# A change to a kernel

A Trainium2 kernel in raw Bass. Each change is traced through the code before it is run; then its result is given, and at the end why.

## The inputs

From the reference program:

~~~python
D_MODEL = 1024
BATCH = 1
SEQ = 512
DEPTH = 2
CTX_LEN = 256
GRID_W = 64
D_MIX = D_MODEL
ML_HEADS = 4
ML_DV = D_MIX // (2 * ML_HEADS)
ML_DK = ML_DV // 2
ML_CHUNK = 64
CONV_W = 5
NA_HEADS = 8
NA_DH = (D_MIX - ML_HEADS * ML_DV) // NA_HEADS
NA_WIN_H = 8
NA_WIN_W = 16
NA_QB = 16
NA_BAND_W = 2 * NA_WIN_W
ROPE_BASE = 10000.0
PEER_HEADS = 8
PEER_NKEYS = 128
PEER_EXPERTS = PEER_NKEYS * PEER_NKEYS
PEER_TOPK = 16
PEER_DKEY = 256
PEER_TB = 128
N_MOD = 6
ML_QK_W = 2 * ML_HEADS * ML_DK
ML_V_W = ML_HEADS * ML_DV
ML_G_W = 4 * ML_HEADS
NA_W = NA_HEADS * NA_DH
D_IN = ML_QK_W + 2 * ML_V_W + ML_G_W + 3 * NA_W
DEEPNORM_ALPHA = (2.0 * DEPTH) ** 0.25
DEEPNORM_BETA = (8.0 * DEPTH) ** -0.25
LN_EPS = 1e-5
kernel_name = 'hybrid_mlstm_natten_peer_dit'
_drawn_inputs = setup_inputs
def setup_inputs(seed: int = 0) -> dict:
    key = jax.random.key(seed)
    ks = jax.random.split(key, 20)
    f32 = jnp.float32
    def nrm(k, shape, scale):
        return scale * jax.random.normal(k, shape, f32)
    L = DEPTH
    gate_base = jnp.repeat(jnp.array([0.0, 3.0, 0.0, 3.0], f32), ML_HEADS)
    return {
        'x': nrm(ks[0], (BATCH, SEQ, D_MODEL), 1.0),
        'c': nrm(ks[1], (BATCH, D_MODEL), 1.0),
        'ctx': nrm(ks[2], (BATCH, CTX_LEN, D_MODEL), 1.0),
        'c_ctx': nrm(ks[3], (D_MODEL,), 1.0),
        'ada_w': nrm(ks[4], (L, D_MODEL, N_MOD * D_MODEL), D_MODEL ** -0.5),
        'ada_b': nrm(ks[5], (L, N_MOD * D_MODEL), 0.02),
        'w_in': nrm(ks[6], (L, D_MODEL, D_IN), D_MODEL ** -0.5),
        'b_gate': gate_base + nrm(ks[7], (L, ML_G_W), 0.1),
        'conv_w': nrm(ks[8], (L, CONV_W, ML_QK_W), CONV_W ** -0.5),
        'ml_norm_w': 1.0 + nrm(ks[9], (L, ML_V_W), 0.1),
        'na_rpb': nrm(ks[10], (L, NA_HEADS, 2 * NA_WIN_H - 1, 2 * NA_WIN_W - 1), 0.1),
        'w_out': nrm(ks[11], (L, D_MIX, D_MODEL), DEEPNORM_BETA * D_MIX ** -0.5),
        'ln1_w': 1.0 + nrm(ks[12], (L, D_MODEL), 0.1),
        'ln1_b': nrm(ks[13], (L, D_MODEL), 0.02),
        'peer_wq': nrm(ks[14], (L, D_MODEL, PEER_HEADS * PEER_DKEY), D_MODEL ** -0.5),
        'peer_keys': nrm(ks[15], (L, PEER_HEADS, 2, PEER_NKEYS, PEER_DKEY // 2), (PEER_DKEY // 2) ** -0.5),
        'peer_up': nrm(ks[16], (L, PEER_EXPERTS, D_MODEL), D_MODEL ** -0.5),
        'peer_down': nrm(ks[17], (L, PEER_EXPERTS, D_MODEL), DEEPNORM_BETA),
        'ln2_w': 1.0 + nrm(ks[18], (L, D_MODEL), 0.1),
        'ln2_b': nrm(ks[19], (L, D_MODEL), 0.02),
    }
def setup_inputs(seed=0):
    import zlib
    import numpy as np
    out = dict(_drawn_inputs(seed))
    spreads = {}
    factors = {'na_rpb': 4.967}
    for name, (base, spread) in spreads.items():
        noise = np.random.default_rng([zlib.crc32(name.encode()), seed]).standard_normal(out[name].shape)
        drawn = base * np.exp(spread * noise) if base else spread * noise
        out[name] = jnp.asarray(drawn.astype(out[name].dtype))
    for name, factor in factors.items():
        out[name] = (out[name] * factor).astype(out[name].dtype)
    return out
~~~

## The kernel

This version passes the check below. Parts that the changes do not touch are left out, as marked.

~~~python
import itertools
from contextlib import ExitStack
import numpy as np
import concourse.bass as bass
from concourse import mybir
F32 = mybir.dt.float32
U32 = mybir.dt.uint32
BF16 = mybir.dt.bfloat16
ALU = mybir.AluOpType
ACT = mybir.ActivationFunctionType
AX = mybir.AxisListType
P = 128
D = 1024
KD = D // P
L = 2
CTX, SEQ = 256, 512
NT, NCT = (CTX + SEQ) // P, CTX // P
T = CTX + SEQ
GRID_W = 64
ROWS = SEQ // GRID_W
MLH, DV, DK = 4, 128, 64
NAH, DH = 8, 64
QB, BAND, WIN = 16, 32, 16
NBAND = GRID_W // QB
BAND_LO = [min(max(b * QB - WIN // 2, 0), GRID_W - BAND) for b in range(NBAND)]
LOC = ROWS * BAND
N_MOD = 6
SH1, SC1, G1, SH2, SC2, G2 = range(N_MOD)
D_IN = 3088
COL_ML, COL_V, COL_O, COL_G, COL_NQ, COL_NK, COL_NV = 0, 512, 1024, 1536, 1552, 2064, 2576
PH, NKEY, TOPK = 8, 128, 16
NEXP = NKEY * NKEY
ALPHA = (2.0 * L) ** 0.25
EPS = 1e-5
# ... lines 35 to 41 stand in the diff
ADA_GROUP = 4 * 512
ADA_GROUPS = L * N_MOD * D // ADA_GROUP
ADA_PER_LAYER = ADA_GROUPS // L
ADA_FIRST_JOB = 17
ADA_STRIDE = KD + 1
def ada_vectors(i):
    return [(2 * i + g // 2, g % 2) for g in range(4)]
def ada_after_job(n):
    m = n - ADA_FIRST_JOB
    group, k = 1 + m // ADA_STRIDE, m % ADA_STRIDE
    return (group, k) if m >= 0 and group < ADA_GROUPS and k < KD else None
def ada_closed_after(n):
    m = n - ADA_FIRST_JOB
    return 1 + m // ADA_STRIDE if m >= 0 and m % ADA_STRIDE == KD - 1 and 1 + m // ADA_STRIDE < ADA_GROUPS else None
C_ID, C_ROT, C_TRI, C_IOTA, C_KEEP, C_MASK, C_COS, C_SIN, C_END = 0, 128, 256, 512, 528, 528, 1552, 2064, 2576
def shape_constants():
    c = np.zeros((P, C_END), np.float32)
    p = np.arange(P)
    c[:, C_ID:C_ID + P] = np.eye(P)
    for m in range(P):
        if m % DK < DK // 2:
            c[m + DK // 2, C_ROT + m] = -1.0
        else:
            c[m - DK // 2, C_ROT + m] = 1.0
    c[:, C_TRI:C_TRI + P] = np.where(p[:, None] <= p[None, :], 0.0, MASKED)
    c[:, C_TRI + P:C_TRI + 2 * P] = np.where(p[:, None] >= p[None, :], 0.0, MASKED)
    c[:, C_IOTA:C_IOTA + TOPK] = np.arange(TOPK)
    for b in range(NBAND):
        q = b * QB + p % QB
        lo = np.clip(q - WIN // 2, 0, GRID_W - WIN)
        k = BAND_LO[b] + np.arange(BAND)
        ok = (k[None] >= lo[:, None]) & (k[None] < lo[:, None] + WIN)
        c[:, C_MASK + b * LOC:C_MASK + (b + 1) * LOC] = np.tile(np.where(ok, 0.0, MASKED), (1, ROWS))
    pos, nf = np.arange(SEQ), DK // 4
    inv = np.float32(10000.0) ** (-np.arange(nf, dtype=np.float32) / nf)
    ang = np.concatenate([(pos // GRID_W)[:, None] * inv, (pos % GRID_W)[:, None] * inv], -1).astype(np.float32)
    c[:, C_COS:C_COS + SEQ] = np.cos(ang).T[p % (DK // 2)]
    c[:, C_SIN:C_SIN + SEQ] = np.sin(ang).T[p % (DK // 2)]
    return c
class Chain:
    def __init__(self, eng, sem, token=None):
        self.eng, self.sem, self.token, self.n = eng, sem, token, 0
    def link(self, ins):
        self.n += 1
        ins.then_inc(self.sem, 1)
        self.eng.wait_ge(self.sem, self.n)
        return ins
    def restart(self):
        self.eng.sem_inc(self.token, 1)
        self.eng.sem_clear(self.sem)
        self.n = 0
def proj_jobs(l):
    jobs = []
    if l:
        jobs += [("T", k, "c", "va"[k % 2]) for k in range(KD)]
        for g in range(2):
            jobs += [("G", g, "x", "a"), ("G", g, "c", "a")]
        jobs += [("M", 2, "c", "a"), ("M", 3, "c", "a")] + [("V", t, "c", "va"[t % 2]) for t in range(NCT)]
        jobs += [("R", 0, "x", "v"), ("R", 1, "x", "v"), ("K", 0, "c", "a"), ("K", 1, "c", "a"),
                 ("X", 0, "x", "v"), ("K", 2, "c", "a"), ("R", 2, "x", "v"), ("K", 3, "c", "a"), ("R", 3, "x", "v")]
    else:
        for k in range(KD):
            jobs += [("T", k, "x", "v"), ("T", k, "c", "a")]
        for g in range(2):
            jobs += [("G", g, "x", "a"), ("G", g, "c", "a")]
        def ml(c):
            return [("M", c, "x", "a"), ("M", c, "c", "a")]
        jobs += ml(0) + ml(1) + [("X", 0, "x", "v")] + ml(2) + [("R", 0, "x", "v")] + ml(3) + [("R", 1, "x", "v")]
        for kind in "QK":
            for c in range(4):
                jobs += [(kind, c, "x", "va"[c % 2]), (kind, c, "c", "av"[c % 2])]
                if kind == "Q" and c < 2:
                    jobs.append(("R", 2 + c, "x", "v"))
        for t in range(NT):
            jobs.append(("V", t, "x", "va"[t % 2]))
        for t in range(NT):
            jobs.append(("O", t, "x", "a"))
    for t in range(NCT) if l else list(range(NCT, NT)) + list(range(NCT)):
        jobs.append(("B", t, "x", "v" if l else "va"[t % 2]))
    return jobs
def value_jobs(jobs):
    return sum(j[0] == "B" for j in jobs)
def chunk_order(l):
    return [("M", 2), ("M", 3)] + [("K", c) for c in range(4)] if l else [(kind, c) for kind in "MQK" for c in range(4)]
def before_mixing(l):
    return "R" if l else "O"
SECTIONS = (COL_NQ, COL_NK, COL_O, COL_NV, COL_V, COL_ML)
BANDS_SECTION = SECTIONS.index(COL_NV)
SLICES = 4
PIECES = 4
CTX_AT = NT - NCT
SCORE_PLAN = {(CTX_AT - 1, 5): ((0,), 5, 13), (CTX_AT - 1, 6): ((1, 2), 0, 16), (CTX_AT - 1, 7): ((3, 4), 0, 16),
              (CTX_AT, 0): ((5, 6, 7), 0, 14), (CTX_AT, 1): ((8, 9, 10), 2, 16), (CTX_AT, 2): ((11, 12, 13), 0, 16),
              (CTX_AT, 3): ((14, 15), 0, 8)}
SCORE_SLOTS = 5
LAST_TURN_AT = 14
TURN_X = (CTX_AT, 3, 8)
FIRST_AHEAD = (CTX_AT, 4, 2)
AHEAD_TWO = (5, 12)
SECTION_GAP = 2
def slot_number(t, h, k):
    return (t * PH + h) * TOPK + k
def scores_in_slot(t, h, k):
    if (t, h) not in SCORE_PLAN:
        return []
    heads, a, b = SCORE_PLAN[t, h]
    m = len(heads) * KD
    return [(heads[x // KD], x % KD) for x in range(m * (k - a) // (b - a), m * (k + 1 - a) // (b - a))] if a <= k < b else []
def scores_kept_after():
    out = {}
    for t, h in SCORE_PLAN:
        for k in range(TOPK):
            for n, kk in scores_in_slot(t, h, k):
                if kk == KD - 1:
                    out.setdefault(slot_number(t, h, k) + 1, []).append(n)
    return out
def ahead_plan():
    at, kept = {}, {}
    free = [n for n in range(slot_number(*FIRST_AHEAD), NT * PH * TOPK) for _ in range(1 + (n % TOPK in AHEAD_TWO))]
    for x in range(len(SECTIONS)):
        for y in range(KD * PIECES):
            end = free.pop(0)
            at.setdefault(end, []).append((x, y // PIECES, y % PIECES))
        if x < len(SECTIONS) - 1:
            for a in range(PIECES):
                kept[end + 1 + a] = (x, a)
            free = [n for n in free if n > end + SECTION_GAP]
    return at, kept
ACCUMULATORS = ((0, 1), (6, 7))
def tile_at(l, n):
    return (n + NCT) % NT
def mix_at(l, t):
    return (t - NCT) % NT if l < L - 1 else t
KEEP_LOW = 5376
STATES = NT - 1
def scan_tile(d, n):
    return n if d == 0 else (NCT - 1 - n if n < NCT else NT - 1 - (n - NCT))
def scan_place(d, t):
    return [scan_tile(d, n) for n in range(NT)].index(t)
def inter_slot(l, d, t):
    if l:
        return t - NCT
    if d == 1 and t < NCT:
        return 0 if t == 0 else None
    return t - 1 if t else None
def inter_slots(l, d):
    return sorted((inter_slot(l, d, t), t) for t in range(NCT if l else 0, NT) if inter_slot(l, d, t) is not None)
TURN_TILES = tuple(sorted(range(NT), key=lambda t: min(scan_place(d, t) for d in range(2))))
SETTLE_AT = ((10, 12, 14), (10, 12), (10, 11, 13))
MODULATE_AT = (11, 14)
MODULATE_EARLY = (1, 3)
SQRT_AT = 14
TURN_UNIT, TURN_AT, TURNED_AT = 4, 6, 13
KEY_AT = 5
DIAGS = 4
FOLDS = 4 * PH
FOLD_AT = (1, 3, 5, 7)
FOLD_EVAC_AT = (3, 5, 7, 9)
LATE_KEY_AT = 11
def attention_pairs(l):
    return [(b, c) for b in range(NBAND + (NCT if l < L - 1 else 0)) for c in range(NAH // 2)]
JOB_SLOTS = 4
OUT_BANK = (6, 7)
def mlstm_tile_at(p, lag, tiles):
    k = p - lag
    return k if 0 <= k < tiles else None
def turn_items(l):
    pairs, tiles, items = len(attention_pairs(l)), NT - (0 if l < L - 1 else NCT), []
    for p in range(pairs + 1):
        if p >= 1:
            items += [("job", 2 * (p - 1)), ("job", 2 * (p - 1) + 1)]
        if mlstm_tile_at(p, 2, tiles) is not None:
            items.append(("tile", mlstm_tile_at(p, 2, tiles)))
    return items
BAND_DMAS = NBAND * (P // BAND)
def last_job(jobs, kind):
    return max(n for n, j in enumerate(jobs) if j[0] == kind) + 1
def first_job(jobs, kind):
    return min(n for n, j in enumerate(jobs) if j[0] == kind)
def job_bank(jobs, l, n):
    b = first_job(jobs, "B")
    return n % (7, 8)[l] if n < b else 4 + (n - b) % 3
def bank_user(jobs, l, n):
    users = [m for m in range(n) if job_bank(jobs, l, m) == job_bank(jobs, l, n)]
    return users[-1] if users else None
def chunk_end(jobs, chunk):
    return max(n for n, j in enumerate(jobs) if j[:2] == chunk) + 1
def ordinals(jobs):
    count, out = {"v": 0, "a": 0}, []
    for j in jobs:
        count[j[3]] += 1
        out.append(count[j[3]])
    return out
def build(nc, xin, cT, consts, ada_w, ada_b, w_in, wg, bg, convw, ml_norm_w, bias, w_out, ln1, wqT, keysT,
          updown, ln2, mod_d, negm_d, out):
    with ExitStack() as ctx:
        def sb(name, shape, dt=F32):
            return ctx.enter_context(nc.sbuf_tensor(name, shape, dt))
        X = sb("X", [P, NT, D])
        CN = sb("CN", [P, C_KEEP])
        modcol = sb("modcol", [P, L, 4, 4, 2])
        sT = sb("sT", [P, KD, 2])
        sT32 = sb("sT32", [P, KD, 32])
        one_sc1 = sb("one_sc1", [P, 1])
        one_sc2 = sb("one_sc2", [P, 1])
        epsc = sb("epsc", [P, 1])
        ARENA_W = 46176
        arena = sb("arena", [P, ARENA_W])
        ident = CN[:, C_ID:C_ID + P]
        rot = CN[:, C_ROT:C_ROT + P]
        iota = CN[:, C_IOTA:C_IOTA + TOPK]
        class Region:
            def __init__(self, at=0):
                self.at = at
            def __call__(self, *shape):
                n = int(np.prod(shape))
                v = arena[:, self.at:self.at + n]
                self.at += n
                assert self.at <= ARENA_W, self.at
                if len(shape) == 2:
                    return v.rearrange("p (a b) -> p a b", a=shape[0])
                if len(shape) == 3:
                    return v.rearrange("p (a b c) -> p a b c", a=shape[0], b=shape[1])
                if len(shape) == 4:
                    return v.rearrange("p (a b c d) -> p a b c d", a=shape[0], b=shape[1], c=shape[2])
                return v
        r = Region()
        adaw = r(KD // 2, 2, ADA_GROUP)
        adab0 = r(512)
        modrow0 = r(512)
        def mod_scalar(l, v, i, cnd):
            return modcol[:, l, 2 * v + i // 4, i % 4, cnd:cnd + 1]
        r = Region()
        mlqk = r(4, T)
        nq_at = r.at
        nq = r(4, T)
        nk = r(4, T)
        vband_at = r.at
        vband = r(2 * NBAND + NCT, 512)
        vml_at = r.at
        vml = r(NT, MLH, DV + 1)
# ... lines 283 to 306 left out
        li, lf, lnl, cum = [r(T)[0:8, :] for _ in range(4)]
# ... lines 308 to 312 left out
        gate_lines = [[r(T)[0:8, :] for _ in range(6)]]
# ... lines 314 to 389 left out
        probT = [r(512) for _ in range(JOB_SLOTS - 1)] + [Region(ARENA_W - 512)(512)]
# ... lines 391 to 502 left out
        def _(e):
# ... lines 504 to 653 left out
        def _(e):
# ... lines 655 to 680 left out
            for l in range(L):
# ... lines 682 to 687 left out
                def keep_clock(bank, n):
                    for _ in range(n):
# ... lines 690 to 742 left out
                for n, (kind, i, part, ev) in enumerate(jobs):
# ... lines 744 to 771 left out
                    elif kind in "MQK":
                        c = chunk_order(l).index((kind, i))
# ... lines 774 to 785 left out
                    elif kind in "VO":
                        s = "VO".index(kind)
# ... lines 788 to 822 left out
                H = heads_of[l][0]
# ... lines 824 to 860 left out
                def bank_for(item):
                    s = items.index(item)
# ... lines 863 to 964 left out
                for h in range(1, LEAD + 1):
# ... lines 966 to 968 left out
                    if h == 1:
                        e.wait_ge(sem("experts.y_read"), nt - 1)
                        for k in range(EARLY):
# ... lines 972 to 1041 left out
                def folding_unit(h, turn=None):
                    for k in range(TOPK):
                        if k == TURN_AT and turn is not None:
                            turn_u(turn)
                        if k in FOLD_AT:
                            fold(h + LEAD + 1, FOLD_AT.index(k))
# ... lines 1048 to 1051 left out
                        if h or k >= EARLY:
# ... lines 1053 to 1082 left out
        def _(e):
# ... lines 1084 to 1088 left out
            for l in range(L):
# ... lines 1090 to 1215 left out
                def keep_probT(n):
# ... lines 1217 to 1221 left out
                    bank, a0 = ps[4 + items.index(("job", n)) % 2], first_key(n)
# ... lines 1223 to 1250 left out
                for p in range(len(pairs) + 1):
# ... lines 1252 to 1262 left out
                    k = mlstm_tile_at(p, 2, NT - t0)
                    if k is not None:
                        t = t0 + k
                        e.wait_ge(sem("mixer.mlT"), k + 1)
                        bank = ps[4 + items.index(("tile", k)) % 2]
                        e.activation(mixT[:, mix_at(l, t), 0:MLH, :], bank.rearrange("p (h t) -> p h t", h=MLH), ACT.Copy).then_inc(sem("mixer.mlT_evac"), 1)
                meet(e, "act")
                nt = NT - t0
                def root_first(m):
                    e.wait_ge(sem("experts.var1"), m + 1)
                    e.activation(sd[:, 0:1], mv[:, 1:2], ACT.Sqrt, bias=epsc[:, 0:1]).then_inc(sem("experts.sd1"), 1)
                def fold_out(h, q):
                    n, c, j = 4 * h + q, 2 * h + q // 2, q % 2
                    e.wait_ge(sem("experts.wk_mm"), n + 1)
                    e.activation(wk[:, c, 4 * j:4 * j + 4, :], ps[6 + n % 2][:, :].rearrange("p (k n) -> p k n", k=4), ACT.Copy).then_inc(sem("experts.wk_evac"), 1)
                def keep_uT(t):
                    e.wait_ge(sem("experts.uT_mm"), t + 1)
                    e.sem_inc(sem("act_token"), 1)
                    e.wait_ge(sem("experts.key_mm"), t * PH)
                    e.sem_inc(sem("act_token"), 1)
                    for j in range(2):
                        ins = e.activation(uTs[:, 4 * j:4 * j + 4, :], ps[4 + j][:, :].rearrange("p (k n) -> p k n", k=4), ACT.Copy)
                    ins.then_inc(sem("experts.uT_ready"), 1)
                def gate_exp(un, slot):
                    e.wait_ge(sem("experts.route_done"), un + 1)
                    e.sem_inc(sem("act_token"), 1)
                    e.activation(gate_all[:, bass.ds(slot * TOPK, TOPK)], gate_all[:, bass.ds(slot * TOPK, TOPK)], ACT.Exp).then_inc(sem("experts.gexp"), 1)
                def root(t):
                    e.wait_ge(sem("experts.var2"), t + 1)
                    e.sem_inc(sem("act_token"), 1)
                    e.activation(sd2[:, 0:1], mv2[:, 1:2], ACT.Sqrt, bias=epsc[:, 0:1]).then_inc(sem("experts.sd2"), 1)
                def make_diag(un, k, own_slot):
                    e.wait_ge(sem("experts.act_done"), un * TOPK + (k + 1))
                    e.activation(weights[:, k:k + 1], acts[:, k:k + 1], ACT.Copy, scale=gate_all[:, bass.ds(own_slot * TOPK + k, 1)]).then_inc(sem("experts.weight"), 1)
                    e.wait_ge(sem("experts.weight"), un * TOPK + (k + 1))
                    if not (isinstance(un, int) and un * TOPK + k < DIAGS):
                        e.wait_ge(sem("experts.slot_done"), un * TOPK + (k + 1 - DIAGS))
                    e.activation(diag[:, k % DIAGS, :], ident, ACT.Copy, scale=weights[:, k:k + 1]).then_inc(sem("experts.diag_ready"), 1)
                def keep_score(n):
                    e.wait_ge(sem("experts.key_mm"), CTX_AT * PH + n + 1)
                    if SCORE_SLOTS <= n < PH:
                        e.wait_ge(sem("experts.route_read"), CTX_AT * PH + n - SCORE_SLOTS + 2)
                    e.activation(kept_score(n), ps[2 + n % 2][:, 0:2 * NKEY].rearrange("p (f n) -> p f n", f=2), ACT.Copy).then_inc(sem("ahead.score_kept"), 1)
                def keep_x(k):
                    e.wait_ge(sem("ahead.turned"), k + 1)
                    e.activation(uTx[:, k, :], ps[4 + k % 2][:], ACT.Identity, scale=mod_scalar(l + 1, SC1, k, 1),
                                 bias=mod_scalar(l + 1, SH1, k, 1)).then_inc(sem("ahead.u_kept"), 1)
                def keep_piece(x, a):
                    e.wait_ge(sem("ahead.slice_mm"), KD * (x + 1))
                    bank = ps[2 + a][:]
                    if SECTIONS[x] == COL_NQ:
                        ins = e.activation(nq_grid(l + 1, a), bank.rearrange("p (r b c) -> p r b c", r=ROWS, b=NBAND), ACT.Copy, scale=DH ** -0.5)
                    elif SECTIONS[x] == COL_NK:
                        ins = e.activation(nk[:, a, CTX:T], bank, ACT.Copy)
                    elif SECTIONS[x] == COL_V:
                        e.wait_ge(sem("experts.route_read"), (CTX_AT + 1) * PH + VML_SCORES + 1)
                        ins = e.activation(vml[:, NCT + a, :, 0:DV], bank.rearrange("p (h d) -> p h d", h=MLH), ACT.Copy)
                    elif SECTIONS[x] == COL_O:
                        ins = e.activation(sigo[:, NCT + a, :], bank, ACT.Copy)
                    elif SECTIONS[x] == COL_NV:
                        ins = e.activation(vlat1[:, a, :], bank, ACT.Copy)
                    else:
                        ins = e.activation(raw4[:, a, 262:262 + SEQ], bank, ACT.Copy)
                    ins.then_inc(sem("ahead.kept"), 1)
                def beside(t, h, k):
                    at = slot_number(t, h, k)
                    for n in scores_kept_at.get(at, ()):
                        keep_score(n)
                    if (t, h, k) == (CTX_AT, 1, 0):
                        keep_uT(CTX_AT + 1)
                    if 0 <= at - slot_number(*TURN_X) - 1 < KD:
                        keep_x(at - slot_number(*TURN_X) - 1)
                    if at in ahead_kept_at:
                        keep_piece(*ahead_kept_at[at])
                def slot(un, k, own_slot):
                    e.wait_ge(sem("experts.dot_done"), un * TOPK + (k + 1))
                    e.activation(acts[:, k:k + 1], dots[:, k:k + 1], ACT.Gelu_apprx_tanh).then_inc(sem("experts.act_done"), 1)
                    if k == 0:
                        e.wait_ge(sem("experts.gate_ready"), un + 1)
                    make_diag(un, k, own_slot)
                def opening_unit():
                    for k in range(EARLY, TOPK):
                        slot(0, k, PH - LEAD)
                        if k in FOLD_EVAC_AT:
                            fold_out(LEAD + 1, FOLD_EVAC_AT.index(k))
                        if k == OPEN_EXP_AT:
                            gate_exp(1, PH - LEAD + 1)
                def unit(t, h, route, own_slot, settled=None, folded=None, turned=None, ahead=False):
                    un = t * PH + h
                    for k in range(TOPK):
                        slot(un, k, own_slot)
                        if isinstance(un, int) and un == 1 and k == 0:
                            gate_exp(LEAD, 0)
                        if ahead:
                            beside(t, h, k)
                        if folded is not None and k in FOLD_EVAC_AT:
                            fold_out(folded, FOLD_EVAC_AT.index(k))
                        if k == EXP_AT and route:
                            gate_exp(un + LEAD, h)
                        if k == SQRT_AT and settled is not None:
                            root(settled)
                        if k == TURNED_AT and turned is not None:
                            keep_uT(turned)
                def tile(t, more):
                    first, last = t == 0, PH - 1
                    turned = t + 1 if more else None
                    if q_ctx and t >= CTX_AT:
                        for h in range(PH):
                            unit(t, h, more or h < PH - LEAD, (h - LEAD) % PH, t - 1 if h == 1 else None, ahead=True)
                    elif first:
                        opening_unit()
                        for h in range(1, PH - LEAD - 1):
                            unit(t, h, True, (h - LEAD) % PH, None, h + LEAD + 1, turned if h == TURN_UNIT else None)
                    else:
                        unit(t, 0, True, PH - LEAD)
                        unit(t, 1, True, PH - LEAD + 1, t - 1)
                        with e.Fori(2, TURN_UNIT) as h:
                            unit(t, h, True, h - LEAD)
                        unit(t, TURN_UNIT, True, TURN_UNIT - LEAD, turned=turned)
                    if q_ctx and t == CTX_AT - 1:
                        for h in range(PH - LEAD - 1, PH):
                            unit(t, h, True, h - LEAD, ahead=True)
                    elif not q_ctx or t < CTX_AT:
                        unit(t, PH - LEAD - 1, True, PH - 2 * LEAD - 1)
                        with e.Fori(PH - LEAD, last) as h:
                            unit(t, h, more, h - LEAD)
                        unit(t, last, more, last - LEAD)
                    if not more:
                        if q_ctx:
                            e.wait_ge(sem("experts.slot_done"), NT * PH * TOPK)
                            for a in range(PIECES):
                                keep_piece(len(SECTIONS) - 1, a)
                        root(t)
                        return
                    if not first:
                        e.wait_ge(sem("experts.tile_done"), t)
                        e.sem_inc(sem("act_token"), 1)
                    e.wait_ge(sem("experts.slot_done"), (t + 1) * PH * TOPK)
                    e.sem_inc(sem("act_token"), 1)
                    sums = [ps[x] for x in ACCUMULATORS[t % 2]]
                    e.activation(ysb[:, 0:512], sums[0][:], ACT.Copy)
                    if q_ctx and t >= CTX_AT:
                        e.activation(ysb[0:64, 512:D], sums[1][64:P, :], ACT.Copy)
                        ins = e.activation(ysb[64:P, 512:D], sums[1][0:64, :], ACT.Copy)
                    else:
                        ins = e.activation(ysb[:, 512:D], sums[1][:], ACT.Copy)
                    ins.then_inc(sem("experts.acc_free"), 1)
                root_first(0)
                for q in range(4):
                    fold_out(0, q)
                e.wait_ge(sem("experts.uT_mm"), 1)
                for j in range(2):
                    ins = e.activation(uTs[:, 4 * j:4 * j + 4, :], ps[4 + j][:, :].rearrange("p (k n) -> p k n", k=4), ACT.Copy)
                ins.then_inc(sem("experts.uT_ready"), 1)
                for m in range(1, nt - 1):
                    root_first(m)
                gate_exp(0, PH - LEAD)
                for q in range(4):
                    fold_out(1, q)
                root_first(nt - 1)
                for k in range(EARLY):
                    slot(0, k, PH - LEAD)
                for q in range(4):
                    fold_out(LEAD, q)
                for t in range(nt):
                    tile(t, t + 1 < nt)
        @block.gpsimd
        def _(e):
# ... lines 1431 to 1513 left out
        def _(e):
# ... lines 1515 to 1537 left out
            for l in range(L):
# ... lines 1539 to 1547 left out
                def conv(c):
                    lo = 0 if (q_ctx or c >= 2) else 260
                    for part in "xc":
                        if ("M", c, part, "a") in jobs:
                            e.wait_ge(sem("mixer.proj_evac_a"), evac_no[jobs.index(("M", c, part, "a"))])
# ... lines 1553 to 1757 left out
                H, stat, rstd, bns, den, rden, _, shifts = heads_of[l]
# ... lines 1759 to 1872 left out
                if True:
# ... lines 1874 to 1879 left out
                            e.sem_inc(sem("experts.dve_token"), 1)
                            S = [kept_score(un - CTX_AT * PH)[:, hf] for hf in range(2)]
                        else:
                            e.wait_ge(sem("experts.key_mm"), un + 1)
                            e.sem_inc(sem("experts.dve_token"), 1)
                            S = [ps[bank][:, hf * NKEY:(hf + 1) * NKEY] for hf in range(2)]
                        e.max(tv[:, 0, 0:8], S[0])
                        yield
                        lc.link(e.max(tv[:, 1, 0:8], S[1]))
                        yield
                        for hf in range(2):
                            e.max_index(ti[:, hf, 0:8], tv[:, hf, 0:8], S[hf])
                            yield
                        e.match_replace(sc[:, 0, :], tv[:, 0, 0:8], S[0], LOWEST)
                        yield
                        e.match_replace(sc[:, 1, :], tv[:, 1, 0:8], S[1], LOWEST).then_inc(sem("experts.route_read"), 1)
                        e.wait_ge(sem("experts.route_read"), un + 2)
                        e.sem_inc(sem("experts.dve_token"), 1)
                        yield
                        e.max(tv[:, 0, 8:16], sc[:, 0, :])
                        yield
                        lc.link(e.max(tv[:, 1, 8:16], sc[:, 1, :]))
                        yield
                        for hf in range(2):
                            e.max_index(ti[:, hf, 8:16], tv[:, hf, 8:16], sc[:, hf, :])
                            yield
                        lc.link(e.tensor_tensor(cand.rearrange("p (a b) -> p a b", a=TOPK), tv[:, 0, :].unsqueeze(2).to_broadcast([P, TOPK, TOPK]),
                                                tv[:, 1, :].unsqueeze(1).to_broadcast([P, TOPK, TOPK]), ALU.add))
                        yield
                        lc.link(e.max(tt[:, 0:8], cand))
                        yield
                        e.max_index(pos[:, 0:8], tt[:, 0:8], cand)
                        yield
                        lc.link(e.match_replace(cand2, tt[:, 0:8], cand, LOWEST))
                        yield
                        lc.link(e.max(tt[:, 8:16], cand2))
                        yield
                        lc.link(e.max_index(pos[:, 8:16], tt[:, 8:16], cand2))
                        yield
                        e.tensor_scalar(hilo[:, 0, :], pos, 4, None, ALU.logical_shift_right)
                        lc.link(e.tensor_scalar(hilo[:, 1, :], pos, 15, None, ALU.bitwise_and))
                        yield
                        for hf in range(2):
                            o3 = oh.rearrange("p (k a) -> p k a", k=TOPK)
                            lc.link(e.tensor_tensor(o3, hilo[:, hf, :].unsqueeze(2).to_broadcast([P, TOPK, TOPK]),
                                                    iota.unsqueeze(1).to_broadcast([P, TOPK, TOPK]), ALU.is_equal))
                            yield
                            lc.link(e.tensor_tensor(o3, o3, ti[:, hf, :].unsqueeze(1).to_broadcast([P, TOPK, TOPK]), ALU.mult))
                            yield
                            lc.link(e.tensor_reduce(e1[:, hf, :], o3, AX.X, ALU.add))
                            yield
                        lc.link(e.tensor_scalar(e1[:, 0, :], e1[:, 0, :], float(NKEY), float(l * NEXP), ALU.mult, ALU.add))
                        yield
                        e.tensor_tensor(eidx_all[:, bass.ds(slot * UN, UN)], e1[:, 0, :], e1[:, 1, :], ALU.add)
                        e.tensor_scalar(gate_all[:, bass.ds(slot * UN, UN)], tt, tt[:, 0:1], None, ALU.subtract).then_inc(sem("experts.route_done"), 1)
                        e.wait_ge(sem("experts.route_done"), un + 1)
                        yield
                    def stage_index(slot, half):
                        e.tensor_copy(idx16[:, 8 * half:8 * half + 8], eidx_all[:, bass.ds(slot * UN + 8 * half, 8)]).then_inc(sem("experts.idx_ready"), 1)
                    def gate_norm(un, slot):
                        e.wait_ge(sem("experts.gexp"), un + 1)
                        e.sem_inc(sem("dve_token"), 1)
                        g = gate_all[:, bass.ds(slot * TOPK, TOPK)]
                        lc.link(e.tensor_reduce(gsum[:, 0:1], g, AX.X, ALU.add))
                        lc.link(e.reciprocal(gsum[:, 1:2], gsum[:, 0:1]))
                        lc.link(e.tensor_scalar(g, g, gsum[:, 1:2], None, ALU.mult))
                        e.sem_inc(sem("experts.gate_ready"), 1)
                    def early_dots():
                        lc.restart()
                        lc.link(e.tensor_copy(u, u_next))
                        for k in range(EARLY):
                            e.wait_ge(sem(f"rows{k}"), 32 * u_before + 16)
                            e.tensor_tensor_reduce(ring[k].bitcast(BF16)[:, 0:D], ring[k][:, 0:D], u, 1.0, 0.0, ALU.mult, ALU.add, dots[:, k:k + 1]).then_inc(sem("experts.dot_done"), 1)
                    def dot(un, k):
                        e.wait_ge(sem(f"rows{k % RING}"), un * 32 + (32 * u_before + 16 * (k // RING + 1)))
                        e.wait_ge(sem("experts.dot_done"), un * TOPK + (k - 1))
                        e.tensor_tensor_reduce(prod[:, k % 2, :], ring[k % RING][:, 0:D], u, 1.0, 0.0, ALU.mult, ALU.add, dots[:, k:k + 1]).then_inc(sem("experts.dot_done"), 1)
                    def opening_unit():
                        lc.restart()
                        steps = itertools.chain(route(1, PH - LEAD + 1, 5), route(LEAD, 0))
# ... lines 1960 to 1966 stand in the diff
                            if k == OPEN_NORM_AT:
                                gate_norm(1, PH - LEAD + 1)
                        assert next(steps, None) is None
                    def unit(t, h, next_slot, route_next, more_steps, more_at):
                        un = t * PH + h
                        lc.restart()
                        steps = route(un + LEAD, h) if route_next else iter(())
                        for k in range(TOPK):
                            dot(un, k)
                            if isinstance(un, int) and un == 1 and k == OPEN_LAST_NORM_AT:
                                gate_norm(LEAD, 0)
                            if k % RING == RING - 1:
                                stage_index(next_slot, k // RING)
                            for _ in range(3):
                                next(steps, None)
                            if k in more_at:
                                next(more_steps, None)
                            if k == EXP_AT:
                                assert next(steps, None) is None
                            if k == NORM_AT and route_next:
                                gate_norm(un + LEAD, h)
                    def rows_of(t):
                        return X[:, tile_at(l, t), :]
                    def modulate(t, changed):
                        if changed:
                            e.wait_ge(sem("experts.u_rows_changed"), 32)
                        e.wait_ge(sem("experts.uT_mm"), t)
                        e.sem_inc(sem("dve_token"), 1)
                        lc.link(e.tensor_tensor(u_next, rows_of(t), sc2r, ALU.mult))
                        yield
                        e.tensor_tensor(u_next, u_next, sh2r, ALU.add).then_inc(sem("experts.u_ready"), 1)
                        yield
                    def settle(t, late, direct=False):
                        xt = rows_of(t)
                        if late:
                            e.wait_ge(sem("experts.g_row_changed"), 16)
                        if direct:
                            sums = [ps[x] for x in ACCUMULATORS[t % 2]]
                            e.wait_ge(sem("experts.tile_done"), t)
                            e.wait_ge(sem("experts.slot_done"), (t + 1) * PH * TOPK)
                            e.tensor_tensor(ysb[:, 0:512], sums[0][:], g2r[:, 0:512], ALU.mult)
                            if late:
                                e.tensor_tensor(ysb[0:64, 512:D], sums[1][64:P, :], g2r[64:P, 512:D], ALU.mult)
                                ins = e.tensor_tensor(ysb[64:P, 512:D], sums[1][0:64, :], g2r[0:64, 512:D], ALU.mult)
                            else:
                                ins = e.tensor_tensor(ysb[:, 512:D], sums[1][:], g2r[:, 512:D], ALU.mult)
                            lc.link(ins)
                            e.sem_inc(sem("experts.acc_free"), 1)
                        else:
                            e.wait_ge(sem("experts.acc_free"), t + 2)
                            e.sem_inc(sem("dve_token"), 1)
                            lc.link(e.tensor_tensor(ysb, ysb, g2r, ALU.mult))
                        e.sem_inc(sem("experts.g2_used"), 1)
                        yield
                        lc.link(e.scalar_tensor_tensor(out=ysb, in0=xt, scalar=ALPHA, in1=ysb, op0=ALU.mult, op1=ALU.add))
                        yield
                        e.bn_stats(lns2[:, 0, :], ysb[:, 0:512])
                        yield
                        lc.link(e.bn_stats(lns2[:, 1, :], ysb[:, 512:D]))
                        yield
                        lc.link(e.bn_aggr(mv2, lns2.rearrange("p a b -> p (a b)")))
                        e.sem_inc(sem("experts.var2"), 1)
                        yield
                        lc.link(e.scalar_tensor_tensor(out=ysb, in0=ysb, scalar=mv2[:, 0:1], in1=ln2r[:, 0, :], op0=ALU.subtract, op1=ALU.mult))
                        yield
                        e.wait_ge(sem("experts.sd2"), t + 1)
                        e.sem_inc(sem("dve_token"), 1)
                        lc.link(e.reciprocal(sd2[:, 1:2], sd2[:, 0:1]))
                        yield
                        lc.link(e.scalar_tensor_tensor(out=xt, in0=ysb, scalar=sd2[:, 1:2], in1=ln2r[:, 1, :], op0=ALU.mult, op1=ALU.add))
                        e.sem_inc(sem("experts.tile_done"), 1)
                        yield
                    def of_ctx(t):
                        return l < L - 1 and t >= NT - NCT
                    def tile(t, more, first):
                        if not first:
                            lc.restart()
                            e.wait_ge(sem("experts.dot_done"), t * PH * TOPK)
                            lc.link(e.tensor_copy(u, u_next))
                        settling = iter(()) if first else settle(t - 1, of_ctx(t - 1))
# ... lines 2047 to 2068 left out
                        if not more:
                            lc.restart()
                            for _ in settle(t, of_ctx(t), direct=True):
# ... lines 2072 to 2082 left out
                    for _ in route(0, PH - LEAD, 4):
# ... lines 2084 to 2142 left out
~~~

## The check

Each version is built for the chip and then run in the instruction-level simulator with its race detector on. The run must end, and the outputs must be finite and agree with the reference within bounds. A version can fail by a data race, a semaphore race, a deadlock, NaN or inf, wrong values, a read of memory that it has not written, or a refusal by the build. The simulator fills memory that was never written with NaN and refuses most reads of bytes that still belong to an earlier tile. The race detector takes semaphore waits and drains, with what follows from them, as order. Queue order serves between TensorE's matmuls and transposes, except in the row-tile case below; on another engine it does not order a compute instruction's write after an earlier compute instruction's read, whatever the distance. It also counts as data races, when nothing orders them, two engines on one PSUM bank and 32-partition quadrant, reads included; two matmuls from different row tiles of one tiling mode into one bank and quadrant; and two Pool instructions in which different Q7 cores both read or both write the same 16 partitions, the cores being counted from each operand's start partition. A wait on an engine's compute instruction covers its earlier compute instructions. Most reads of SBUF or PSUM bytes last written under another tensor's name are refused, padding included.

## Change 1, to the kernel above

~~~diff
--- before.py
+++ after.py
@@ -35,7 +35,7 @@
 LOWEST = -3.0e38
 MASKED = -1.0e30
 RING = 8
-EARLY = 2
+EARLY = 4
 EXP_AT, NORM_AT = 11, 14
 OPEN_EXP_AT, OPEN_NORM_AT, OPEN_LAST_NORM_AT = 9, 11, 2
 LEAD = 2
@@ -1960,7 +1960,7 @@
                         next(steps)
                         for k in range(EARLY, TOPK):
                             dot(0, k)
-                            for _ in range(4):
+                            for _ in range(6):
                                 next(steps, None)
                             if k % RING == RING - 1:
                                 stage_index(PH - LEAD + 1, k // RING)
~~~

### Trace

1. The diff, hunk by hunk.
 - Hunk 1 sets `EARLY` to 4 instead of 2. In the printed lines this touches the ACT prelude `slot(0, k, PH - LEAD)`, ACT `opening_unit`, the PE prelude `for k in range(EARLY)` and guard `if h or k >= EARLY`, DVE `early_dots` (`ring[0..3]`, `rows0..3`, `dots`, `experts.dot_done`), and DVE `opening_unit`.
 - Hunk 2 makes the DVE opening unit draw 6 route steps per k instead of 4.

2. Are the route steps still placed soundly? The printed part of `route` has 6 yields to `route_read`, 4 more to the second `max_index` pair, 7 to `hilo`, 6 in the `hf` loop, then 2: 25 in all.
 - One `next(steps)` comes first. Before, k=2..7 gave 1+24=25 at k=7. Now k=4..7 gives 1+24=25 at k=7.
 - `stage_index(PH - LEAD + 1, 0)` at k=7 therefore still finds route 1 finished, and its `wait_ge(route_done, 2)` has been issued.
 - At the end there are 1+72=73 draws against 50 yields, so `assert next(steps, None) is None` holds. Before there were 57.
 - `gate_norm(1, ...)` at k=11 waits for `gexp` 2, which ACT makes at k=9 after `route_done` 2. This closes.

3. Do four early dots work on DVE? `early_dots` waits for `rows0..3` at 32*u_before+16 and writes each product over its own ring row.
 - The first ordinary dot is k=4. It waits for `dot_done` >= 3 and writes `prod[:, 0, :]`, which no early dot uses.
 - The Pool lines that fill the rows are left out.

4. Do four early diags fit on ACT? `diag[:, k % DIAGS, :]` with `DIAGS = 4` gives buffers 0, 1, 2, 3. The guard `un * TOPK + k < DIAGS` skips `slot_done` for exactly k=0..3, and nothing is reused. At k=4, `slot_done` >= 1 protects diag 0. `EARLY` equal to `DIAGS` is the largest value that fits without reusing a diag buffer.

5. What else hangs on k inside ACT's opening loop? The loop is `for k in range(EARLY, TOPK)`, with `if k in FOLD_EVAC_AT: fold_out(LEAD + 1, FOLD_EVAC_AT.index(k))`, and `FOLD_EVAC_AT = (3, 5, 7, 9)`.
 - Before: k=2..15 met 3, 5, 7, 9, so q=0..3 of head 3 were evacuated.
 - Now: k=4..15 meets only 5, 7, 9, so q=1, 2, 3. `fold_out(3, 0)` is never issued.
 - The ACT prelude evacuates heads 0, 1 and `LEAD`=2 only, and unit h=1 takes head 4 (`h + LEAD + 1`). No printed line makes up the loss.

6. Does PE drop the matching fold? `folding_unit` runs `for k in range(TOPK)`, and `if k in FOLD_AT` with (1, 3, 5, 7) stands outside `if h or k >= EARLY`. Called with h=0, it still folds head 3 for q=0..3, n=12..15. ACT's `wk_mm` waits (14, 15, 16 for q=1..3) can be met, but the result of n=12 in `ps[6]` is never copied into `wk[:, 6, 0:4, :]`.

7. Counts of `experts.wk_evac`: heads 0 to 2 give 12. Head 3 now gives 3, total 15 instead of 16. After head 4 it is 19 instead of 20, and after head 7 it is 31 instead of `FOLDS` = 32. The bodies of `fold` and of the key matmul are left out, so the exact threshold is not shown; a count of all four evacuations for head 3 would be 16.

8. Who could supply the sixteenth? The next increment is `fold_out(4, 0)`, in ACT unit 1 after `slot(1, 3)`, which needs `dot_done` >= 20.
 - DVE unit 1 issues `dot(1, 0)` and then enters `route(3)`, which waits for `key_mm` >= 4 on its ordinary branch.
 - If PE's key matmul of head 3 waits for `wk_evac` 16, the ring is PE on ACT, ACT on DVE's later dots, DVE on `key_mm` 4. None moves.
 - Even if a later placement let this one through, a final wait for 32 could never be met from 31.

9. Without such a wait, PE would read the unwritten eighth of `wk` for head 3, the part into which the fold is never copied, giving stale data. A bank race is less likely: a fold n guarded by `wk_evac` >= n-1 would merely wait longer, because the count now trails by one.

10. Weighing. The retuned 6 steps, the diag depth and the dot buffers hold. The certain fault is the lost `fold_out(3, 0)`, with PE still producing its fold and `wk_evac` permanently one short. A count-based wait on PE then starves and closes the ring in the first tile. The forecast is a deadlock, with a read of stale `wk` as the lesser alternative, because the PE wait itself is not printed.

Verdict before the run: it deadlocks (chance of passing: 3 in 100).

### Result

The version deadlocked.

~~~text
DeadlockException: Deadlock detected!
simulate(): machine quiescent with 7 timeline(s) still parked — deadlock:
  Core 0: PE waits for ACT, ACT waits for PE.
  The program has branches, so an instruction said to be still to come may never run.
  Core 0: PE is stuck at I-2344 (EventSemaphore, just before kernel.py:938): experts.wk_evac (Sem196) is 15 and must be >= 16. ACT I-9885 (Activation, kernel.py:1277) would add 1, but comes 22 instructions after I-9851, where ACT is stuck; 46 more instructions would add to it.
  Core 0: ACT is stuck at I-9851 (Activation, kernel.py:1300): experts.slot_done (Sem164) is 11 and must be >= 12. PE I-2355 (Matmult, kernel.py:962) would add 1, but comes 10 instructions after I-2344, where PE is stuck; 964 more instructions would add to it.
  Core 0: SP is stuck at I-175 (DMACopy, kernel.py:642): experts.wk_mm (Sem153) is 16 and must be >= 32. PE I-2376 (Matmult, kernel.py:930) would add 1, but comes 25 instructions after I-2344, where PE is stuck; 47 more instructions would add to it.
  Core 0: DVE is stuck at I-21895 (EventSemaphore, just before kernel.py:1886): experts.key_mm (Sem158) is 3 and must be >= 4. PE I-2352 (Matmult, kernel.py:938) would add 1, but comes 8 instructions after I-2344, where PE is stuck; 58 more instructions would add to it.
  Core 0: PL is stuck at I-20267 (EventSemaphore, just before kernel.py:1489): experts.slot_done (Sem164) is 11 and must be >= 12. PE I-2355 (Matmult, kernel.py:962) would add 1, but comes 10 instructions after I-2344, where PE is stuck; 964 more instructions would add to it.
~~~

## Trying a fix

Steps 5 to 8 found it. PE holds at `experts.wk_evac` 15 of 16, the increment of the lost `fold_out(3, 0)`; ACT and PL need `experts.slot_done` 12, and DVE `experts.key_mm` 4. The repair issues that evacuation once, before ACT's shortened opening loop.

~~~diff
--- before.py
+++ after.py
@@ -1342,4 +1342,6 @@
                     make_diag(un, k, own_slot)
                 def opening_unit():
+                    for q in range(sum(at < EARLY for at in FOLD_EVAC_AT)):
+                        fold_out(LEAD + 1, q)
                     for k in range(EARLY, TOPK):
                         slot(0, k, PH - LEAD)
~~~

With `EARLY` 4 the sum is 1, so `fold_out(3, 0)` runs once and the count reaches 16 for head 3 and 32 at the end. PE issues that fold at k=1, before it needs the diag of slot 4, so the added `wk_mm` wait for 13 should close no ring. The remaining risk is a left-out Pool or PE line that depends on two early rows; the failing run passed those early slots without a race. Chance of passing: 84 in 100.

The patched version passed the check.

The run confirms the cause: with `fold_out(3, 0)` issued before the loop the check passes, though the patched version was not run on a chip. The patch cures the fault and keeps `EARLY` at 4. ACT now waits for that fold before `slot(0, 4)`. That PE needs no later slot first rested on left-out lines; the pass bears it out.

## Why change 1 failed

The deciding rule comes from the message and the code: a wait cannot be met when the increments it still needs lie behind another engine's wait that needs the waiter to go on. In the passing kernel, `EARLY = 2` kept k=3 inside ACT's opening loop, so all four positions of `FOLD_EVAC_AT` were met. A chip would hang too (not run), since the Trainium skill's "Debugging Trainium Hangs" names unsatisfiable semaphore waits as a cause.

The trace in hindsight. The forecast was right, and the real cause was reached. Step 5 decided it by running ACT's k range against `FOLD_EVAC_AT`; step 7 had the exact count of 15 against 16.

Step 8 has a wrong ring: "ACT on DVE's later dots". ACT never reached unit 1; it parked at k=15 of the opening unit, where `make_diag` waits for `slot_done` >= 15+1-4 = 12, which PE itself owes. DVE's wait on `key_mm` 4 was as described, but DVE is a bystander to the cycle of PE and ACT.

Step 9 says "the unwritten eighth of `wk` for head 3". Four folds fill a head, so it is a quarter.

Steps 7 to 9 rested on PE's left-out wait; the failing run settles it at 16. The final wait for 32 on `wk_evac` in step 8 was a guess, and neither the failing run nor the pass of the patched version shows it.

To carry over. When a constant moves the start or the end of a loop, check every list of k positions tested inside that loop on each engine, and recount the semaphore those positions increment.
